# A change to a kernel

A Trainium2 kernel in raw Bass. Each change is traced through the code before it is run; then its result is given, and at the end why.

## The inputs

From the reference program:

~~~python
D_MODEL = 1024
BATCH = 1
SEQ = 256
DEPTH = 1
DEC_BATCH = 8
DEC_SEQ = 8
PAST_LEN = 1024
PAGE_SIZE = 128
HEAD_DIM = 64
MIX_WIDTH = D_MODEL
SB_WIDTH = MIX_WIDTH // 2
DIFF_WIDTH = MIX_WIDTH - SB_WIDTH
SB_HEADS = SB_WIDTH // HEAD_DIM
DIFF_HEADS = DIFF_WIDTH // (2 * HEAD_DIM)
PROJ_WIDTH = 3 * SB_WIDTH + 3 * DIFF_WIDTH
N_EXPERTS = 32
TOP_K = 4
D_FF = D_MODEL
SWIGLU_LIMIT = 7.0
SWIGLU_ALPHA = 1.702
Q_BLOCK = 128
EXPERT_BLOCK = 128
LN_EPS = 1e-5
DEEPNORM_ALPHA = (2.0 * DEPTH) ** 0.25
DEEPNORM_BETA = (8.0 * DEPTH) ** -0.25
NEG_INF = -1e30
kernel_name = "hybrid_sb_diff_moe_deepnorm_step"
~~~

The reference program's inputs, by name, type and shape:

~~~text
x_prompt: float32 [1, 256, 1024]
x_sample: float32 [8, 8, 1024]
cache_sb_k: float32 [1, 80, 128, 8, 64]
cache_sb_v: float32 [1, 80, 128, 8, 64]
cache_diff_k: float32 [1, 80, 128, 4, 2, 64]
cache_diff_v: float32 [1, 80, 128, 4, 128]
page_table: int32 [8, 8]
w_in: float32 [1, 1024, 3072]
lambda_q1: float32 [1, 64]
lambda_k1: float32 [1, 64]
lambda_q2: float32 [1, 64]
lambda_k2: float32 [1, 64]
subln_g: float32 [1, 128]
w_out: float32 [1, 1024, 1024]
ln1_g: float32 [1, 1024]
ln1_b: float32 [1, 1024]
w_router: float32 [1, 1024, 32]
b_router: float32 [1, 32]
w_gate_up: float32 [1, 32, 1024, 2048]
b_gate_up: float32 [1, 32, 2048]
w_down: float32 [1, 32, 1024, 1024]
b_down: float32 [1, 32, 1024]
ln2_g: float32 [1, 1024]
ln2_b: float32 [1, 1024]
~~~

## The kernel

This version passes the check below. Parts that the changes do not touch are left out, as marked.

~~~python
from contextlib import ExitStack
import numpy as np
import concourse.bass as bass
from concourse import mybir
ALU = mybir.AluOpType
ACT = mybir.ActivationFunctionType
AX = mybir.AxisListType
F32 = mybir.dt.float32
I32 = mybir.dt.int32
U32 = mybir.dt.uint32
P = 128
D = 1024
KD = D // P
PROMPT, DEC_B, DEC_T = 256, 8, 8
SAMPLES = DEC_B * DEC_T
TOKENS = PROMPT + SAMPLES
BLOCKS = [(0, 128), (128, 128), (256, 64)]
PROJ = 3 * D
HD = 64
PAST, PAGE = 1024, 128
EXPERTS, TOP_K = 32, 4
SLOTS = 64
MAX_EXTRA = (TOKENS * TOP_K) // SLOTS - 1
GROUP = 4
TABLE_ITEMS = 64
BANK = 512
SLOT = 2048
RING = 12
SEED = 1
LIMIT, SIG_ALPHA = 7.0, 1.702
EPS = 1e-5
DEEP = 2.0 ** 0.25
LAM_INIT = 0.8 - 0.6
Q_SCALE = HD ** -0.5
NEG = -1e30
SLOPES = [2.0 ** (-8.0 * (h + 1) / 4) for h in range(4)]
# ... lines 37 to 43 stand in the diff
CONST_W = _at
def constants():
    t = np.zeros((P, CONST_W), np.float32)
    def put(name, a):
        at, n = CONST[name]
        t[:, at:at + n] = a
    i, j = np.arange(P)[:, None], np.arange(P)[None, :]
# ... lines 51 to 58 left out
    slope = np.array(SLOPES)[group]
    put("sbias", np.where(real, slope * (np.arange(PAST)[None, :] - (PAST + q)), 0.0))
    n = np.arange(120)[None, :] - 56
    own = (n >= 0) & (n < 8)
    put("nbias", np.where(own & (n <= q), slope * (n - q), NEG))
# ... lines 64 to 71 stand in the diff
    return t
class Count:
    def __init__(self, eng, sem):
        self.eng, self.sem, self.n, self.turn = eng, sem, 0, None
    def enter(self, turn, per, start=0):
        self.turn, self.per, self.first, self.start = turn, per, self.n, start
    def leave(self, turns):
        assert self.n - self.first == self.per, (self.sem, self.n - self.first, self.per)
        self.n = self.first + self.per * turns
        self.turn = None
    def wait(self, back=0):
        v = self.n - back
        self.eng.wait_ge(self.sem, v if self.turn is None else self.turn * self.per + (v - self.start * self.per))
    def next(self, k=1):
        self.n += k
        self.wait()
    def mark(self, ins, k=1):
        ins.then_inc(self.sem, k)
        self.n += k
        return self
    def link(self, ins):
        self.mark(ins)
        self.wait()
def decoder_step(nc, a, out, consts, scratch):
# ... lines 96 to 102 stand in the diff
        psum = ctx.enter_context(nc.psum_tensor("psum", [P, 8, BANK], F32))
        top = [0]
        def sem(name):
            return ctx.enter_context(nc.semaphore(name))
        def room(n, at=None):
            start = top[0] if at is None else at
            if at is None:
                top[0] += n
            assert start + n <= 52800, start + n
            return arena[:, start:start + n]
        ring = room(RING * SLOT)
        slot = [ring[:, s * SLOT:(s + 1) * SLOT] for s in range(RING)]
# ... lines 115 to 118 left out
        const = {n: tab[:, at:at + w] for n, (at, w) in CONST.items()}
        ident = const["ident"]
# ... lines 121 to 137 left out
        pool_done = sem("pool_done")
# ... lines 139 to 159 left out
        def load_pages(sp, b, s, pages, reuse=False):
# ... lines 161 to 185 left out
        with nc.Block() as block:
# ... lines 187 to 201 left out
            def _(pe):
# ... lines 203 to 205 left out
                for n, b in enumerate((2, 0, 1)):
                    t0, nt = BLOCKS[b]
# ... lines 208 to 219 left out
                def prompt_columns(b, n, k):
                    col = k * PROJ + n * 512
# ... lines 222 to 243 left out
                def turn(n):
                    b, i = (2, 0, 1)[n // 4], n % 4
                    nt = BLOCKS[b][1]
                    for h in range(4):
                        ins = nc.tensor.transpose(psum[:, 6 + n % 2, h * P:h * P + nt],
                                                  qk_rows[0:nt, b, i * 512 + h * P:i * 512 + (h + 1) * P],
                                                  ident[0:nt, 0:nt])
                    done.mark(ins)
# ... lines 252 to 271 left out
            def projection_copies(eng, me, own):
# ... lines 273 to 279 left out
                for b in (2, 0, 1):
                    t0, nt = BLOCKS[b]
# ... lines 282 to 292 left out
                def copy_turned(n):
                    b, i = (2, 0, 1)[n // 4], n % 4
                    t0, nt = BLOCKS[b]
# ... lines 296 to 299 left out
                    scale = Q_SCALE if i % 2 == 0 else 1.0
# ... lines 301 to 335 left out
            def _(pool):
                nc.gpsimd.memset(q_all, 0.0).then_inc(pool_done, 1)
                acts, dves = Count(pool, act_done), Count(pool, dve_done)
                acts.n, dves.n = 3, 3
                for b in (2, 0):
                    acts.next(3)
                    dves.next(3)
                    for n, what in NEW_ROWS.items():
                        pool.dma_start(out[(what, b)], proj_dst(b, n, slice(0, BLOCKS[b][1]))).then_inc(rows_out, 16)
# ... lines 345 to 349 left out
        soft, stick, prob = room(NKP), room(NKP), room(NKP)
        wT = [room(NCH * P).rearrange("p (k r) -> p k r", k=NCH) for _ in range(2)]
# ... lines 352 to 358 stand in the diff
        Z = [psum[:, 0:2, :].rearrange("p b c -> p (b c)"), psum[:, 2:4, :].rearrange("p b c -> p (b c)")]
        BY_KIND = (4, 7)
# ... lines 361 to 371 left out
        factor_ready = sem("factor_ready")
        mixed = [sem("mixed_sb"), sem("mixed_diff")]
# ... lines 374 to 380 stand in the diff
            return WHO[:j + 1].count(e or WHO[j])
        KEYS, WEIGHTS = ((0, 1, 2, 3, 7, 8, 9, 10), tuple(range(14, 22))), ((4, 5, 6), (11, 12, 13))
# ... lines 383 to 391 left out
        with nc.Block() as block:
            def copy_bank(eng, turn, j):
                eng.wait_ge(turned, turn * TURNS + (j + 1))
                src = psum[:, 5 + j % 2, :]
                y = 0 if j in KEYS[0] + WEIGHTS[0] else 1
                if j in KEYS[y]:
                    n = KEYS[y].index(j)
                    eng.wait_ge(scored, 4 * turn + ((n // 4 + 1) * y + SEED))
                    dst, src = kT[n // 4][:, :, (n % 4) * P:(n % 4 + 1) * P], src.rearrange("p (h k) -> p h k", h=4)
                else:
                    n = WEIGHTS[y].index(j)
                    k0, k1 = 4 * n, min(4 * n + 4, NCH)
                    eng.wait_ge(mixed[y], turn - 1 + SEED)
# ... lines 405 to 407 left out
                else:
                    nc.scalar.activation(dst, src, ACT.Copy).then_inc(copied["act"], 1)
            def banks(me, eng, turn, js):
# ... lines 411 to 413 left out
            def skip(me, eng, turn, js):
                k = sum(WHO[j] == me for j in js)
                if k:
                    before = turn * PER_TURN[me] + so_far(js[0], me) - (WHO[js[0]] == me)
                    eng.wait_ge(copied[me], before + SEED)
                    eng.sem_inc(copied[me], k)
            @block.sync
            def _(sp):
                for n, what in NEW_ROWS.items():
                    sp.dma_start(out[(what, 1)], proj_dst(1, n, slice(0, P))).then_inc(last_rows_out, 16)
# ... lines 424 to 448 left out
            def _(pool):
# ... lines 450 to 465 stand in the diff
                    pe.sem_inc(s, SEED)
                unused = {0: WEIGHTS[0] + WEIGHTS[1], DEC_B: KEYS[0] + KEYS[1]}
                def bank_free(turn, j):
                    last = j - 2
                    while isinstance(turn, int) and last in unused[turn]:
# ... lines 471 to 475 left out
                    pe.wait_ge(copied[e], turn * PER_TURN[e] + (n + SEED))
                def bank_copied(turn, j):
                    pe.wait_ge(copied[WHO[j]], turn * PER_TURN[WHO[j]] + (so_far(j) + SEED))
# ... lines 479 to 490 left out
                def score_keys(b, y):
                    if y == 0:
                        pe.wait_ge(q_ready, b + 1)
                        pe.wait_ge(stick_ready, 2 * b + SEED)
                    else:
                        pe.wait_ge(max_ready, b + SEED)
# ... lines 497 to 644 left out
                def turn(b, first=False):
                    own.enter(b, 4, 0 if first else 1)
                    mine = lambda *js: banks("act", act, b, js)
                    mine(0, 1, 2)
                    if not first:
                        weights(b - 1, 0)
                    mine(3)
                    if first:
                        skip("act", act, b, (4, 5, 6))
                    else:
                        mine(4, 5, 6)
                    mine(7)
                    if not first:
                        weights(b - 1, 1)
                        rows(b - 1, 0)
                    mine(8, 9, 10)
                    if first:
                        skip("act", act, b, (11, 12, 13))
                    else:
                        mine(11, 12, 13)
                    act.wait_ge(z_ready[0], b + 1 + SEED)
                    if first:
                        act.wait_ge(rows_out, 8 * 16)
                        act.wait_ge(last_rows_out, 4 * 16)
                    own.mark(nc.scalar.activation(soft[:, 0:PAST], Z[0], ACT.Abs))
                    own.link(nc.scalar.activation(soft[:, PAST:NK], ZN[0], ACT.Abs))
                    own.link(nc.scalar.activation(soft[:, 0:NK], soft[:, 0:NK], ACT.Exp, scale=-1.0))
                    nc.scalar.activation(soft[:, 0:NK], soft[:, 0:NK], ACT.Ln, bias=1.0).then_inc(log_ready, 1)
                    mine(14, 15, 16)
                    if not first:
                        rows(b - 1, 1)
                    mine(17, 18, 19, 20, 21)
                    own.link(nc.scalar.activation(lam_e[:, 0:1], lam_cols[:, 0:1], ACT.Exp))
# ... lines 678 to 729 left out
            def _(dve):
# ... lines 731 to 764 left out
                        nc.vector.tensor_tensor(prob[:, PAST:NK], ZN[1], own_keys(b, "nbias"), ALU.add
                                                ).then_inc(reduced, 1)
# ... lines 767 to 799 left out
                    own.link(nc.vector.tensor_tensor(soft[:, PAST:NK], soft[:, PAST:NK], own_keys(b, "nmask"), ALU.mult))
# ... lines 801 to 808 left out
                    nc.vector.tensor_tensor(stick[:, PAST:NK], stick[:, PAST:NK], own_keys(b, "nneg"), ALU.add
                                            ).then_inc(stick_ready, 1)
# ... lines 811 to 831 left out
                for u, (y, qb, h0, nh) in enumerate(units):
# ... lines 833 to 856 left out
                    else:
# ... lines 858 to 870 left out
                        own.wait()
# ... lines 872 to 885 left out
                        own.wait()
# ... lines 887 to 892 left out
                        own.wait()
                        dve.sem_inc(p_w[y], 1)
# ... lines 895 to 897 left out
        x1 = room(3 * D).rearrange("p (b d) -> p b d", b=3)
        gates = room(12).rearrange("p (b k) -> p b k", b=3)
        norm_cols = room(64)
# ... lines 901 to 906 stand in the diff
        x1T = room(KD * TOKENS).rearrange("p (k t) -> p k t", k=KD)
        w_route = room(KD * EXPERTS).rearrange("p (k e) -> p k e", k=KD)
        b_route = room(EXPERTS)
# ... lines 910 to 913 left out
        logits = room(EXPERTS)
        picked = room(3 * EXPERTS).rearrange("p (b e) -> p b e", b=3)
# ... lines 916 to 922 stand in the diff
        assert top[0] <= 52800
# ... lines 924 to 930 stand in the diff
        idx8 = small_i[:, 176:200].bitcast(U32).rearrange("p (b k) -> p b k", b=3)
        c_loaded = sem("c_loaded")
        ln_loaded, x1_stored = sem("ln_loaded"), sem("x1_stored")
        order = (2, 0, 1)
# ... lines 935 to 937 left out
        half_moved, var_ready, std_ready, eps_ready = (
            sem("half_moved"), sem("var_ready"), sem("std_ready"), sem("eps_ready"))
        x1_ready, x1_turned, x1_copied, logits_done = (
# ... lines 941 to 948 stand in the diff
        SUM_BANK = (6, 7, 2)
        PROJ_BANK = {0: 4, 1: 0}
        def norm(dve, link, r, nt, n, dst, g, ready, loaded, residual):
            m = n % 3
            stats = norm_cols[0:nt, 36:48].rearrange("p (c s) -> p c s", c=2)
            half = lambda c: slice(c * 512, (c + 1) * 512)
            for c in range(2):
                residual(c)
                link.mark(nc.vector.bn_stats(stats[:, c, :], r[:, half(c)]))
            link.wait()
            mean, var = norm_cols[0:nt, 8 + 2 * m:9 + 2 * m], norm_cols[0:nt, 9 + 2 * m:10 + 2 * m]
            nc.vector.bn_aggr(norm_cols[0:nt, 8 + 2 * m:10 + 2 * m], stats).then_inc(var_ready, 1)
            dve.wait_ge(std_ready, n + 1)
            root = norm_cols[0:nt, 16 + n:17 + n]
            link.link(nc.vector.reciprocal(root, root))
            for c in range(2):
                link.mark(nc.vector.tensor_scalar(r[:, half(c)], r[:, half(c)], mean, root, ALU.subtract, ALU.mult))
            if loaded is not None:
                dve.wait_ge(loaded, 64)
            for c in range(2):
                link.wait()
                link.link(nc.vector.tensor_tensor(r[:, half(c)], r[:, half(c)], ln_rows[0:nt, g, half(c)], ALU.mult))
                nc.vector.tensor_tensor(dst[:, half(c)], r[:, half(c)], ln_rows[0:nt, g + 1, half(c)], ALU.add
                                        ).then_inc(ready, 1)
        with nc.Block() as block:
            @block.sync
            def _(sp):
                for b in order:
                    sp.dma_start(x_again[0:BLOCKS[b][1], b, :], x_dram[b]).then_inc(x_loaded[b], 16)
                sp.dma_start(gain[:, 0:1], a["subln_g"].rearrange("o d -> d o")).then_inc(c_loaded, 16)
                sp.dma_start(w_route, a["w_router"][0].rearrange("(k p) e -> p k e", p=P)).then_inc(c_loaded, 16)
                sp.dma_start(b_route, a["b_router"].to_broadcast([P, EXPERTS])).then_inc(c_loaded, 16)
                for i, n in enumerate(("ln1_g", "ln1_b", "ln2_g", "ln2_b")):
                    sp.dma_start(ln_rows[:, i, :], a[n].to_broadcast([P, D])).then_inc(ln_loaded, 16)
# ... lines 983 to 985 left out
                for n, b in enumerate(order):
                    sp.wait_ge(x1_ready, 2 * n + 2)
                    t0, nt = BLOCKS[b]
# ... lines 989 to 992 left out
            def _(pe):
# ... lines 994 to 1026 left out
                def route(n):
                    t0, nt = BLOCKS[order[n]]
# ... lines 1029 to 1069 left out
            def _(act):
                act.wait_ge(eps_ready, 1)
                for n in range(3):
                    w = min(BANK, 4 * TOKENS - n * BANK)
                    act.wait_ge(sums_done, n + 1)
                    nc.scalar.activation(r_norm[:, n * BANK:n * BANK + w], psum[:, SUM_BANK[n], 0:w], ACT.Ln,
                                         scale=1.0 / P, bias=norm_cols[:, 0:1]).then_inc(root_ready, 1)
                act.wait_ge(root_ready, 3)
                nc.scalar.activation(r_norm, r_norm, ACT.Exp, scale=-0.5).then_inc(root_ready, 1)
                def std(n):
                    nt = BLOCKS[order[n]][1]
                    act.wait_ge(var_ready, n + 1)
                    nc.scalar.activation(norm_cols[0:nt, 16 + n:17 + n], norm_cols[0:nt, 9 + 2 * n:10 + 2 * n], ACT.Sqrt,
                                         bias=norm_cols[0:nt, 0:1]).then_inc(std_ready, 1)
                def copy_x1(n):
                    t0, nt = BLOCKS[order[n]]
# ... lines 1086 to 1098 left out
                for n, b in enumerate(order):
                    nt = BLOCKS[b][1]
                    act.wait_ge(top_ready, n + 1)
                    nc.scalar.activation(gates[0:nt, b, :], top8[0:nt, b, 0:TOP_K], ACT.Exp,
                                         bias=norm_cols[0:nt, 24 + b:25 + b],
                                         accum_out=norm_cols[0:nt, 28 + b:29 + b]).then_inc(gate_ready, 1)
            @block.vector
            def _(dve):
# ... lines 1107 to 1115 left out
                def norm_x1(n):
# ... lines 1117 to 1120 left out
                    def residual(c):
                        cols_ = slice(c * 512, (c + 1) * 512)
# ... lines 1123 to 1144 left out
                        link.mark(nc.vector.tensor_scalar(hot[0:nt, b, k, :], const["slot"][0:nt, 0:EXPERTS],
                                                          which[0:nt, b, k:k + 1], None, ALU.is_equal))
# ... lines 1147 to 1173 left out
                for n, b in enumerate(order):
# ... lines 1175 to 1179 left out
                    link.wait()
                    link.link(nc.vector.tensor_reduce(places[0:nt, :, b, :], hot_tmp[0:nt], AX.X, ALU.add))
                    for k in range(TOP_K):
                        link.mark(nc.vector.tensor_scalar(slot_hot[0:nt, b, k, :], const["slot"][0:nt, :],
                                                          places[0:nt, 0, b, k:k + 1], None, ALU.is_equal))
                        ins = nc.vector.tensor_scalar(item_hot[0:nt, b, k, :], const["slot"][0:nt, 0:TABLE_ITEMS],
                                                      places[0:nt, 1, b, k:k + 1], const["token2"][0:nt, b:b + 1],
                                                      ALU.is_equal, ALU.mult)
                        if k < TOP_K - 1:
                            link.mark(ins)
                    ins.then_inc(places_hot, 1)
                    link.wait()
                link.link(nc.vector.tensor_scalar(started, first_item, const["row"], None, ALU.is_le))
                nc.vector.tensor_reduce(started_col, started, AX.X, ALU.add).then_inc(col_ready, 1)
# ... lines 1194 to 1206 stand in the diff
        top[0] = kept_end
        xg = room(512)
        xgT = room(512)
        bias_row = room(2 * D)
        ones_row = room(SLOTS)
# ... lines 1212 to 1239 stand in the diff
                    body(t)
            with eng.Fori(0, GROUP) as i:
                with eng.If(i < extras):
                    body(i + EXPERTS)
            with eng.If(extras > GROUP):
                with eng.Fori(GROUP, MAX_EXTRA) as i:
# ... lines 1246 to 1256 stand in the diff
                def load_bias(e):
                    sp.dma_start(bias_row[0:1, :], a["b_gate_up"][0, bass.ds(e, 1), :]).then_inc(bias_loaded, 16)
                load_bias(0)
                sp.dma_start(b_down[0:EXPERTS, :], a["b_down"][0]).then_inc(b_down_loaded, 16)
                with sp.Fori(1, EXPERTS) as e:
                    done = sp.value_load(first_i[0:1, bass.ds(e, 1)], min_val=1, max_val=EXPERTS + MAX_EXTRA)
                    for s in range(RING):
                        sp.wait_ge(w_used[s], done)
                        load_weights(sp, e, s)
# ... lines 1266 to 1275 stand in the diff
            def _(pool):
                def gather(t):
                    nc.gpsimd.tensor_copy(idx_now, idx_all[:, bass.ds(t, 1)]).then_inc(idx_copied, 1)
                    pool.wait_ge(idx_copied, t + 1)
                    pool.sem_inc(idx_seen, 1)
# ... lines 1281 to 1309 stand in the diff
                        for h in range(2):
                            col = n * D + h * 512
                            ins = nc.tensor.matmul(psum[64 * h:64 * h + 64, n, :], ones_row[0:1, :],
                                                   bias_row[0:1, col:col + 512], start=True, stop=False)
                    ins.then_inc(bias_used, 1)
                    for k in range(KD):
                        pe.wait_ge(w_loaded[k], loaded)
                        x_k = xgT[:, (k % 4) * P + (k // 4) * 64:(k % 4) * P + (k // 4) * 64 + 64]
                        for n in range(2):
                            for h in range(2):
                                col = n * D + h * 512
# ... lines 1321 to 1331 stand in the diff
                        if r == 0:
                            pe.wait_ge(w_loaded[s], loaded)
                        h_k = hidT[:, (k % 4) * P + (k // 4) * 64:(k % 4) * P + (k // 4) * 64 + 64]
                        for h in range(2):
                            col = r * D + h * 512
                            ins = nc.tensor.matmul(psum[64 * h:64 * h + 64, 4, :], h_k, slot[s][:, col:col + 512],
# ... lines 1338 to 1345 stand in the diff
                                                  ident[0:nt, 0:nt])
                    ins.then_inc(weight_turned, 1)
                    pe.wait_ge(b_down_loaded, 16)
                    pe.wait_ge(weight_copied, 3)
                    for n, b in enumerate(order):
                        nt = BLOCKS[b][1]
                        for c in range(2):
                            if n:
                                pe.wait_ge(base_ready, 2 * (n - 1) + c + 1)
# ... lines 1355 to 1387 stand in the diff
                        nt = BLOCKS[b][1]
# ... lines 1389 to 1407 stand in the diff
                    dve.wait_ge(gate_clamped, t + 1)
                    dve.wait_ge(e_dve, 2 * t + 1)
                    nc.vector.scalar_tensor_tensor(out=up_in, in0=up_in, scalar=1.0, in1=gate_in,
                                                   op0=ALU.add, op1=ALU.mult).then_inc(e_dve, 1)
# ... lines 1412 to 1426 stand in the diff
                                                              None, ALU.mult)
                            else:
                                ins = nc.vector.scalar_tensor_tensor(out=weight[0:nt, b, :], in0=hot[0:nt, b, k, :],
# ... lines 1430 to 1465 stand in the diff
        ((1, DEC_B, DEC_T, 8, HD), "float32"), ((1, DEC_B, DEC_T, 8, HD), "float32"),
# ... lines 1467 to 1470 left out
def build(nc, inputs):
# ... lines 1472 to 1483 left out
    for i, what in enumerate(("sb_k", "sb_v", "diff_k", "diff_v")):
        flat = "a b t h c d -> (a b t) (h c d)" if what == "diff_k" else "a b t h d -> (a b t) (h d)"
        rows = outs[2 + i].rearrange(flat)
# ... lines 1487 to 1494 stand in the diff
    import concourse.bacc as _bacc
# ... lines 1496 to 1500 left out
~~~

## The check

Each version is built for the chip and then run in the instruction-level simulator with its race detector on. The run must end, and the outputs must be finite and agree with the reference within bounds. A version can fail by a data race, a semaphore race, a deadlock, NaN or inf, wrong values, a read of memory that it has not written, or a refusal by the build. The simulator fills memory that was never written with NaN and refuses most reads of bytes that still belong to an earlier tile. The race detector takes semaphore waits and drains, with what follows from them, as order. Queue order serves between TensorE's matmuls and transposes, except in the row-tile case below; on another engine it does not order a compute instruction's write after an earlier compute instruction's read, whatever the distance. It also counts as data races, when nothing orders them, two engines on one PSUM bank and 32-partition quadrant, reads included; two matmuls from different row tiles of one tiling mode into one bank and quadrant; and two Pool instructions in which different Q7 cores both read or both write the same 16 partitions, the cores being counted from each operand's start partition. A wait on an engine's compute instruction covers its earlier compute instructions. Most reads of SBUF or PSUM bytes last written under another tensor's name are refused, padding included.

## Change 1, to the kernel above

~~~diff
--- before.py
+++ after.py
@@ -37,7 +37,7 @@
 CONST = {}
 _at = 0
 for _name, _n in (("ident", P), ("before", P), ("pdist", 256), ("pmask", 256), ("pneg", 256), ("sbias", PAST),
-                  ("nbias", 120), ("nmask", 120), ("nneg", 120), ("slot", P), ("token2", 3),
+                  ("nbias", 120), ("nmask", 120), ("nneg", 120), ("slot", P), ("token2", 3), ("tokens", TOKENS),
                   ("half", 1), ("is_c0", 1), ("is_c1", 1), ("row", 1)):
     CONST[_name] = (_at, _n)
     _at += _n
@@ -64,8 +64,9 @@
     put("nmask", own & (n < q))
     put("nneg", np.where(own & (n < q), 0.0, NEG))
     put("slot", j % SLOTS)
-    put("token2", 2 * (i + np.array([[b[0] for b in BLOCKS]])))
-    put("half", i // 64)
+    put("token2", 2 * (i + np.array([[b[0] for b in BLOCKS]])) + 2)
+    put("tokens", 2 * np.arange(TOKENS)[None, :] + 2)
+    put("half", i // 64 - 2)
     put("is_c0", c == 0)
     put("is_c1", c == 1)
     put("row", i)
@@ -96,7 +97,7 @@
     x_dram = {0: a["x_prompt"][0, 0:128, :], 1: a["x_prompt"][0, 128:256, :],
               2: a["x_sample"].rearrange("b t d -> (b t) d")}
     w_in = a["w_in"][0]
-    x1_dram, y_dram = scratch
+    x1_dram, = scratch
     with ExitStack() as ctx:
         arena = ctx.enter_context(nc.sbuf_tensor("arena", [P, 52800], F32))
         small_i = ctx.enter_context(nc.sbuf_tensor("small_i", [P, 224], I32))
@@ -352,7 +353,6 @@
         q_now = room(2 * P).rearrange("p (y r) -> p y r", y=2)
         o_rows = [room(P) for _ in range(2)]
         o_tmp = room(32).rearrange("p (h q) -> p h q", h=4)
-        zeros = room(D)
         cols = room(64)
         one, neg_max, total, factor, coef, neg_lam, lam_e = (
             cols[:, 0:1], cols[:, 1:9], cols[:, 9:17], cols[:, 17:25], cols[:, 25:26], cols[:, 26:27], cols[:, 27:29])
@@ -374,7 +374,7 @@
         o_copied = [sem("o_sb_copied"), sem("o_diff_copied")]
         o_turned = [sem("o_sb_turned"), sem("o_diff_turned")]
         mix_stored = [sem("sb_stored"), sem("diff_stored")]
-        setup_done, rows_zeroed = sem("setup_done"), sem("rows_zeroed")
+        setup_done = sem("setup_done")
         WHO = ["act" if j in (0, 1, 2, 3, 4, 7, 9, 11, 13, 17, 18, 19, 20, 21) else "dve" for j in range(TURNS)]
         PER_TURN = {e: WHO.count(e) for e in ("act", "dve")}
         def so_far(j, e=None):
@@ -450,16 +450,10 @@
                 pool.wait_ge(rows_out, 8 * 16)
                 pool.wait_ge(last_rows_out, 4 * 16)
                 nc.gpsimd.memset(prob[:, NK:], 0.0).then_inc(pool_done, 1)
-                nc.gpsimd.memset(zeros, 0.0).then_inc(pool_done, 1)
-                pool.wait_ge(pool_done, 3)
-                pool.dma_start(y_dram[EXPERTS * SLOTS:, :].rearrange("(i s) d -> s i d", s=SLOTS),
-                               zeros[0:SLOTS, :].rearrange("p (o d) -> p o d", o=1).to_broadcast([SLOTS, MAX_EXTRA, D])
-                               ).then_inc(rows_zeroed, 16)
                 with pool.Fori(0, DEC_B) as b:
                     pool.wait_ge(z_ready[1], b + SEED)
                     nc.gpsimd.tensor_copy(q_now, q_all[:, bass.ds(b, 1), :, :].rearrange("p b y r -> p (b y) r")
                                           ).then_inc(q_ready, 1)
-                pool.wait_ge(rows_zeroed, 16)
             @block.tensor
             def _(pe):
                 for s in (*z_ready, scored, *mixed, *o_turned):
@@ -901,6 +895,8 @@
         hot = room(12 * EXPERTS).rearrange("p (b k e) -> p b k e", b=3, k=TOP_K)
         weight = room(3 * EXPERTS).rearrange("p (b e) -> p b e", b=3)
         ln_rows = room(4 * D).rearrange("p (n d) -> p n d", n=4)
+        places = room(24).rearrange("p (j b k) -> p j b k", j=2, b=3)
+        slot_token = room(TABLE_ITEMS)
         kept_end = top[0]
         x_again = room(3 * D).rearrange("p (b d) -> p b d", b=3)
         res = room(2 * D).rearrange("p (n d) -> p n d", n=2)
@@ -916,7 +912,6 @@
         rank, sixties, item, at = (room(4 * EXPERTS).rearrange("p (n e) -> p n e", n=4) for _ in range(4))
         end, begin, first_item, started = (room(EXPERTS) for _ in range(4))
         hot_tmp = room(2 * TOP_K * EXPERTS).rearrange("p (j k e) -> p j k e", j=2, k=TOP_K)
-        places = room(24).rearrange("p (j b k) -> p j b k", j=2, b=3)
         slot_hot = room(12 * P).rearrange("p (b k s) -> p b k s", b=3, k=TOP_K)
         item_hot = room(12 * TABLE_ITEMS).rearrange("p (b k i) -> p b k i", b=3, k=TOP_K)
         started_col = room(1)
@@ -924,7 +919,6 @@
         squares, r_norm = x1T.rearrange("p k t -> p (k t)")[:, 0:4 * TOKENS], x1T.rearrange("p k t -> p (k t)")[:, 4 * TOKENS:]
         diffT = mixT[:, 4:8, :].rearrange("p h t -> p (h t)")
         idx_all = small_i[:, 0:64]
-        place_y = small_i[:, 64:76].rearrange("p (b k) -> p b k", b=3)
         count_i, idx_now = small_i[:, 76:77], small_i[:, 77:78]
         first_i = small_i[:, 80:112]
         started_i = small_i[:, 112:176]
@@ -941,8 +935,8 @@
             sem("x1_ready"), sem("x1_turned"), sem("x1_copied"), sem("logits_done"))
         top_ready, gate_ready, logits_read, picked_ready = (
             sem("top_ready"), sem("gate_ready"), sem("logits_read"), sem("picked_ready"))
-        ranked, places_hot, table_done, col_ready, col_turned, idx_ready = (
-            sem("ranked"), sem("places_hot"), sem("table_done"), sem("col_ready"), sem("col_turned"), sem("idx_ready"))
+        ranked, places_hot, table_done, col_ready, col_turned = (
+            sem("ranked"), sem("places_hot"), sem("table_done"), sem("col_ready"), sem("col_turned"))
         dve_link, f_link = sem("dve_link"), sem("final_link")
         one_col = ones[:, 0:1]
         links = []
@@ -1194,13 +1188,8 @@
                 link.mark(nc.vector.tensor_copy(count_i, end[:, EXPERTS - 1:EXPERTS]))
                 link.mark(nc.vector.tensor_copy(first_i, first_item))
                 dve.wait_ge(table_done, 1)
-                nc.vector.tensor_scalar(idx_all, psum[:, 2, 0:TABLE_ITEMS], const["half"], None, ALU.add
-                                        ).then_inc(idx_ready, 1)
-                for rows_, b0, b1 in ((P, 0, 2), (SAMPLES, 2, 3)):
-                    ins = nc.vector.scalar_tensor_tensor(
-                        out=place_y[0:rows_, b0:b1, :], in0=places[0:rows_, 1, b0:b1, :], scalar=float(SLOTS),
-                        in1=places[0:rows_, 0, b0:b1, :], op0=ALU.mult, op1=ALU.add)
-                    link.mark(ins)
+                link.mark(nc.vector.tensor_scalar(idx_all, psum[:, 2, 0:TABLE_ITEMS], const["half"], 0.0, ALU.add, ALU.max))
+                link.mark(nc.vector.tensor_copy(slot_token, psum[:, 2, 0:TABLE_ITEMS]))
                 dve.wait_ge(col_turned, 1)
                 link.mark(nc.vector.tensor_scalar(started_i[0:1, :], psum[0:1, 4, 0:TABLE_ITEMS], 16.0, None, ALU.mult))
                 links.append(link.n)
@@ -1212,28 +1201,33 @@
         gate_in, up_in, sig, hid, hidT, y_rows = (room(512) for _ in range(6))
         b_down, weightT = room(D), room(3 * P).rearrange("p (b t) -> p b t", b=3)
         base = room(3 * D).rearrange("p (b d) -> p b d", b=3)
-        gate_diag = room(8 * P).rearrange("p (b k t) -> p b k t", b=2, k=TOP_K)
+        scatter = room(TOKENS)
+        item_gate = room(3 * TABLE_ITEMS).rearrange("p (b i) -> p b i", b=3)
+        gate_tmp = room(TOP_K * TABLE_ITEMS).rearrange("p (k i) -> p k i", k=TOP_K)
         assert top[0] <= 52800
         b_down_loaded, weight_ready, weight_turned, weight_copied, bias_done, base_ready = (
             sem("b_down_loaded"), sem("weight_ready"), sem("weight_turned"), sem("weight_copied"), sem("bias_done"),
             sem("base_ready"))
         gathered, bias_loaded, xg_turned, xg_copied = (sem("gathered"), sem("bias_loaded"), sem("xg_turned"), sem("xg_copied"))
-        bias_used, hid_ready, hid_turned, hid_copied, y_copied, y_stored = (
-            sem("bias_used"), sem("hid_ready"), sem("hid_turned"), sem("hid_copied"), sem("y_copied"), sem("y_stored"))
+        bias_used, hid_ready, hid_turned, hid_copied, y_copied = (
+            sem("bias_used"), sem("hid_ready"), sem("hid_turned"), sem("hid_copied"), sem("y_copied"))
         idx_seen = sem("idx_seen")
         w_used = [sem(f"w_used{s}") for s in range(RING)]
         gate_clamped, sig_ready, ones_ready, e_dve, idx_copied = (
             sem("gate_clamped"), sem("sig_ready"), sem("ones_ready"), sem("e_dve"), sem("idx_copied"))
+        base_set, scatter_ready, combined, drained = (
+            sem("base_set"), sem("scatter_ready"), sem("combined"), sem("drained"))
         def warm(n):
             for _ in range(n):
                 nc.tensor.matmul(psum[:, 7, :], ident, tab[:, 0:BANK], start=True, stop=True)
         def items(eng, body, midway=None):
             extras = eng.value_load(count_i[0:1, 0:1], min_val=0, max_val=MAX_EXTRA)
+            body(0, first=True)
             if midway is None:
-                with eng.Fori(0, EXPERTS) as t:
+                with eng.Fori(1, EXPERTS) as t:
                     body(t)
             else:
-                with eng.Fori(0, EXPERTS // 4) as t:
+                with eng.Fori(1, EXPERTS // 4) as t:
                     body(t)
                 midway()
                 with eng.Fori(EXPERTS // 4, EXPERTS) as t:
@@ -1246,11 +1240,8 @@
                     with eng.If(i < extras):
                         body(i + EXPERTS)
             return extras
-        picks = ring[:, 0:12 * D].rearrange("p (j d) -> p j d", j=12)
-        picked_up = [sem(f"picked_up{b}") for b in range(3)]
         y_ready, y_out = sem("y_ready"), sem("y_out")
-        combined = sem("combined")
-        COMBINED_BANK = (0, 3)
+        PART = ((5, 6), (7, 2), (0, 1))
         with nc.Block() as block:
             @block.sync
             def _(sp):
@@ -1266,10 +1257,10 @@
                         if s == 0:
                             sp.wait_ge(bias_used, done)
                             load_bias(e)
-                for n, b in enumerate(order):
+                for b in range(3):
                     for c in range(2):
                         cols_ = slice(c * 512, (c + 1) * 512)
-                        sp.wait_ge(y_ready, 2 * n + c + 1)
+                        sp.wait_ge(y_ready, 2 * b + c + 1)
                         sp.dma_start(out[("y", b)][:, cols_], base[0:BLOCKS[b][1], b, cols_]).then_inc(y_out, 16)
                 sp.wait_ge(y_out, 6 * 16)
             @block.gpsimd
@@ -1281,29 +1272,32 @@
                     pool.indirect_dma_start(xg, None, x1_dram,
                                             bass.IndirectOffsetOnAxis(ap=idx_now, axis=0)).then_inc(gathered, 16)
                 gather(0)
-                def body(t):
+                def body(t, first=False):
                     pool.wait_ge(xg_turned, t + 1)
                     gather(t + 1)
-                extras = items(pool, body)
-                pool.wait_ge(y_stored, 32 * extras + 32 * EXPERTS + SEED)
-                pool.sem_inc(idx_seen, 1)
-                for b in order:
-                    nt = BLOCKS[b][1]
-                    for k in range(TOP_K):
-                        pool.indirect_dma_start(picks[0:nt, 4 * b + k, :], None, y_dram, bass.IndirectOffsetOnAxis(
-                            ap=place_y[0:nt, b, k:k + 1], axis=0)).then_inc(picked_up[b], 16)
+                items(pool, body)
             @block.tensor
             def _(pe):
+                pe.sem_inc(combined, SEED)
                 def turn(t):
                     pe.wait_ge(gathered, 16 * t + 16)
                     for c in range(4):
                         ins = nc.tensor.transpose(psum[:, 2, c * P:(c + 1) * P], xg[:, c * P:(c + 1) * P], ident)
                     ins.then_inc(xg_turned, 1)
+                def scatter_rows(b):
+                    t0, nt = BLOCKS[b]
+                    for h in range(2):
+                        r = slice(64 * h, 64 * h + 64)
+                        ins = nc.tensor.matmul(psum[0:nt, PART[b][h], :], scatter[r, t0:t0 + nt], y_rows[r, :],
+                                               start=True, stop=True)
+                    ins.then_inc(combined, 1)
                 warm(2)
                 turn(0)
                 pe.wait_ge(ones_ready, 1)
-                def body(t):
+                def body(t, first=False):
                     pe.wait_ge(xg_copied, t + 1)
+                    if not first:
+                        pe.wait_ge(drained, 3 * t + (SEED - 3))
                     loaded = pe.value_load(started_i[0:1, bass.ds(t, 1)], min_val=16, max_val=16 * EXPERTS)
                     pe.wait_ge(bias_loaded, loaded)
                     for n in range(2):
@@ -1321,11 +1315,17 @@
                                 ins = nc.tensor.matmul(psum[64 * h:64 * h + 64, n, :], x_k, slot[k][:, col:col + 512],
                                                        start=False, stop=(k == KD - 1))
                         ins.then_inc(w_used[k], 1)
-                    turn(t + 1)
+                    if not first:
+                        pe.wait_ge(y_copied, t)
+                        pe.wait_ge(scatter_ready, t)
+                        scatter_rows(0)
+                        scatter_rows(1)
                     pe.wait_ge(hid_ready, t + 1)
                     for c in range(4):
                         ins = nc.tensor.transpose(psum[:, 3, c * P:(c + 1) * P], hid[:, c * P:(c + 1) * P], ident)
                     ins.then_inc(hid_turned, 1)
+                    if not first:
+                        scatter_rows(2)
                     pe.wait_ge(hid_copied, t + 1)
                     for k in range(KD):
                         s, r = KD + k // 2, k % 2
@@ -1338,8 +1338,12 @@
                                                    start=(k == 0), stop=(k == KD - 1))
                         if r == 1:
                             ins.then_inc(w_used[s], 1)
+                    if not first:
+                        pe.wait_ge(drained, 3 * t + (SEED - 1))
+                    turn(t + 1)
                 def bias():
                     pe.wait_ge(weight_ready, 1)
+                    pe.wait_ge(drained, 3 * (EXPERTS // 4 - 1) + SEED)
                     for b in range(3):
                         nt = BLOCKS[b][1]
                         ins = nc.tensor.transpose(psum[0:EXPERTS, 7, b * P:b * P + nt], weight[0:nt, b, :],
@@ -1355,33 +1359,28 @@
                             nc.tensor.matmul(psum[0:nt, 5 + c, :], weightT[0:EXPERTS, b, 0:nt],
                                              b_down[0:EXPERTS, c * 512:(c + 1) * 512], start=True, stop=True
                                              ).then_inc(bias_done, 1)
-                items(pe, body, bias)
-                pe.wait_ge(base_ready, 6)
-                pe.wait_ge(picked_up[order[0]], 64)
-                warm(5)
-                for b in range(2):
-                    pe.wait_ge(picked_up[b], 64)
-                    for c in range(2):
-                        for k in range(TOP_K):
-                            ins = nc.tensor.matmul(psum[:, COMBINED_BANK[b] + c, :], gate_diag[:, b, k, :],
-                                                   picks[:, 4 * b + k, c * 512:(c + 1) * 512],
-                                                   start=(k == 0), stop=(k == TOP_K - 1))
-                        ins.then_inc(combined, 1)
+                    pe.wait_ge(base_ready, 6)
+                extras = items(pe, body, bias)
+                pe.wait_ge(drained, 3 * extras + (3 * EXPERTS + SEED - 3))
+                pe.wait_ge(y_copied, extras + EXPERTS)
+                pe.wait_ge(scatter_ready, extras + EXPERTS)
+                pe.wait_ge(xg_copied, extras + (EXPERTS + 1))
+                for b in range(3):
+                    scatter_rows(b)
             @block.scalar
             def _(act):
-                act.sem_inc(y_stored, SEED)
-                def body(t):
+                for b in range(3):
+                    nt = BLOCKS[b][1]
+                    nc.scalar.activation(base[0:nt, b, :], x1[0:nt, b, :], ACT.Copy, scale=DEEP).then_inc(base_set, 1)
+                def body(t, first=False):
                     act.wait_ge(gate_clamped, t + 1)
                     nc.scalar.activation(sig, gate_in, ACT.Sigmoid, scale=SIG_ALPHA).then_inc(sig_ready, 1)
                     act.wait_ge(hid_turned, t + 1)
                     nc.scalar.activation(hidT, psum[:, 3, :], ACT.Copy).then_inc(hid_copied, 1)
                     act.wait_ge(w_used[RING - 1], t + 1)
-                    act.wait_ge(y_stored, 32 * t + SEED)
+                    if not first:
+                        act.wait_ge(combined, 3 * t + SEED)
                     nc.scalar.activation(y_rows, psum[:, 4, :], ACT.Copy).then_inc(y_copied, 1)
-                    act.wait_ge(y_copied, t + 1)
-                    for h in range(2):
-                        act.dma_start(y_dram[bass.ds(t * SLOTS, SLOTS), h * 512:(h + 1) * 512],
-                                      y_rows[64 * h:64 * h + 64, :]).then_inc(y_stored, 16)
                 def copy_weights():
                     act.wait_ge(weight_turned, 1)
                     for b in range(3):
@@ -1389,19 +1388,44 @@
                         nc.scalar.activation(weightT[0:EXPERTS, b, 0:nt], psum[0:EXPERTS, 7, b * P:b * P + nt], ACT.Copy
                                              ).then_inc(weight_copied, 1)
                 items(act, body, copy_weights)
-                for n, b in enumerate(order):
+                for b in range(3):
                     nt = BLOCKS[b][1]
-                    act.wait_ge(var_ready, 3 + n + 1)
-                    nc.scalar.activation(norm_cols[0:nt, 19 + n:20 + n], norm_cols[0:nt, 9 + 2 * n:10 + 2 * n], ACT.Sqrt,
+                    act.wait_ge(var_ready, 3 + b + 1)
+                    nc.scalar.activation(norm_cols[0:nt, 19 + b:20 + b], norm_cols[0:nt, 9 + 2 * b:10 + 2 * b], ACT.Sqrt,
                                          bias=norm_cols[0:nt, 0:1]).then_inc(std_ready, 1)
             @block.vector
             def _(dve):
+                dve.sem_inc(drained, SEED)
                 nc.vector.memset(ones_row[0:1, :], 1.0).then_inc(ones_ready, 1)
+                link = Count(dve, dve_link)
+                link.n = links[0]
                 def copy_x(t):
                     dve.wait_ge(xg_turned, t + 1)
                     nc.vector.tensor_copy(xgT, psum[:, 2, :]).then_inc(xg_copied, 1)
+                def drain(b, col):
+                    nt = BLOCKS[b][1]
+                    banks = PART[b]
+                    at_once = 2 if banks[1] == banks[0] + 1 else 1
+                    for h in range(0, 2, at_once):
+                        r = base[0:nt, b, h * 512:(h + at_once) * 512].rearrange("p (h d) -> p h d", h=at_once)
+                        ins = nc.vector.scalar_tensor_tensor(out=r, in0=psum[0:nt, banks[h]:banks[h] + at_once, :],
+                                                             scalar=item_gate[0:nt, b, col], in1=r,
+                                                             op0=ALU.mult, op1=ALU.add)
+                    return ins
                 copy_x(0)
-                def body(t):
+                for b in order:
+                    nt = BLOCKS[b][1]
+                    link.link(nc.vector.reciprocal(norm_cols[0:nt, 32 + b:33 + b], norm_cols[0:nt, 28 + b:29 + b]))
+                    link.link(nc.vector.tensor_scalar(gates[0:nt, b, :], gates[0:nt, b, :],
+                                                      norm_cols[0:nt, 32 + b:33 + b], None, ALU.mult))
+                    for k in range(TOP_K):
+                        link.mark(nc.vector.tensor_scalar(gate_tmp[0:nt, k, :], const["slot"][0:nt, 0:TABLE_ITEMS],
+                                                          places[0:nt, 1, b, k:k + 1], gates[0:nt, b, k:k + 1],
+                                                          ALU.is_equal, ALU.mult))
+                    link.wait()
+                    link.link(nc.vector.tensor_reduce(item_gate[0:nt, b, :], gate_tmp[0:nt].rearrange("p k i -> p i k"),
+                                                      AX.X, ALU.add))
+                def body(t, first=False):
                     dve.wait_ge(w_used[KD - 1], t + 1)
                     nc.vector.tensor_scalar(gate_in, psum[:, 0, :], LIMIT, None, ALU.min).then_inc(gate_clamped, 1)
                     nc.vector.tensor_scalar(up_in, psum[:, 1, :], LIMIT, -LIMIT, ALU.min, ALU.max).then_inc(e_dve, 1)
@@ -1412,15 +1436,20 @@
                     dve.wait_ge(e_dve, 2 * t + 2)
                     dve.wait_ge(sig_ready, t + 1)
                     nc.vector.tensor_tensor(hid, up_in, sig, ALU.mult).then_inc(hid_ready, 1)
+                    if first:
+                        dve.wait_ge(base_set, 3)
+                    else:
+                        for b in range(3):
+                            dve.wait_ge(combined, 3 * t + (b + SEED - 2))
+                            if b == 0:
+                                dve.wait_ge(drained, 3 * t + (SEED - 3))
+                            drain(b, bass.ds(t - 1, 1)).then_inc(drained, 1)
+                    nc.vector.tensor_scalar(scatter, const["tokens"], slot_token[:, bass.ds(t, 1)], None, ALU.is_equal
+                                            ).then_inc(scatter_ready, 1)
                     copy_x(t + 1)
                 def residuals():
-                    link = Count(dve, dve_link)
-                    link.n = links[0]
                     for b in order:
                         nt = BLOCKS[b][1]
-                        link.link(nc.vector.reciprocal(norm_cols[0:nt, 32 + b:33 + b], norm_cols[0:nt, 28 + b:29 + b]))
-                        link.link(nc.vector.tensor_scalar(gates[0:nt, b, :], gates[0:nt, b, :],
-                                                          norm_cols[0:nt, 32 + b:33 + b], None, ALU.mult))
                         for k in range(TOP_K):
                             if k == 0:
                                 ins = nc.vector.tensor_scalar(weight[0:nt, b, :], hot[0:nt, b, 0, :], gates[0:nt, b, 0:1],
@@ -1430,36 +1459,26 @@
                                                                      scalar=gates[0:nt, b, k:k + 1], in1=weight[0:nt, b, :],
                                                                      op0=ALU.mult, op1=ALU.add)
                             link.link(ins)
-                            if b < 2:
-                                link.mark(nc.vector.tensor_scalar(gate_diag[:, b, k, :], ident, gates[:, b, k:k + 1], None,
-                                                                  ALU.mult))
-                    link.wait()
                     dve.sem_inc(weight_ready, 1)
+                    dve.wait_ge(drained, 3 * (EXPERTS // 4 - 1) + SEED)
                     for n, b in enumerate(order):
                         nt = BLOCKS[b][1]
                         for c in range(2):
                             cols_ = slice(c * 512, (c + 1) * 512)
                             dve.wait_ge(bias_done, 2 * n + c + 1)
-                            nc.vector.scalar_tensor_tensor(out=base[0:nt, b, cols_], in0=x1[0:nt, b, cols_], scalar=DEEP,
-                                                           in1=psum[0:nt, 5 + c, :], op0=ALU.mult, op1=ALU.add
-                                                           ).then_inc(base_ready, 1)
-                items(dve, body, residuals)
+                            nc.vector.tensor_tensor(base[0:nt, b, cols_], base[0:nt, b, cols_], psum[0:nt, 5 + c, :],
+                                                    ALU.add).then_inc(base_ready, 1)
+                    dve.wait_ge(base_ready, 6)
+                extras = items(dve, body, residuals)
                 link = Count(dve, f_link)
-                for n, b in enumerate(order):
+                dve.wait_ge(drained, 3 * extras + (3 * EXPERTS + SEED - 3))
+                for b in range(3):
                     nt = BLOCKS[b][1]
-                    r = base[0:nt, b, :]
                     def residual(c):
-                        cols_ = slice(c * 512, (c + 1) * 512)
-                        if b < 2:
-                            dve.wait_ge(combined, 2 * b + c + 1)
-                            link.link(nc.vector.tensor_tensor(r[:, cols_], r[:, cols_], psum[:, COMBINED_BANK[b] + c, :], ALU.add))
-                        else:
-                            dve.wait_ge(picked_up[b], 64)
-                            for k in range(TOP_K):
-                                link.link(nc.vector.scalar_tensor_tensor(
-                                    out=r[:, cols_], in0=picks[0:nt, 4 * b + k, cols_], scalar=gates[0:nt, b, k:k + 1],
-                                    in1=r[:, cols_], op0=ALU.mult, op1=ALU.add))
-                    norm(dve, link, r, nt, 3 + n, r, 2, y_ready, None, residual)
+                        if c == 0:
+                            dve.wait_ge(combined, 3 * extras + (3 * EXPERTS + b + SEED - 2))
+                            link.link(drain(b, bass.ds(extras + (EXPERTS - 1), 1)))
+                    norm(dve, link, base[0:nt, b, :], nt, 3 + b, base[0:nt, b, :], 2, y_ready, None, residual)
 OUTS = [((1, PROMPT, D), "float32"), ((DEC_B, DEC_T, D), "float32"),
         ((1, 1, PROMPT, 8, HD), "float32"), ((1, 1, PROMPT, 8, HD), "float32"),
         ((1, 1, PROMPT, 4, 2, HD), "float32"), ((1, 1, PROMPT, 4, 2 * HD), "float32"),
@@ -1487,8 +1506,7 @@
         for b in range(2):
             out[(what, b)] = rows[b * 128:b * 128 + 128, :]
         out[(what, 2)] = outs[6 + i].rearrange(flat)
-    scratch = (nc.dram_tensor("x1_rows", (2 * TOKENS, D // 2), F32, kind="Internal").ap(),
-               nc.dram_tensor("expert_rows", ((EXPERTS + MAX_EXTRA) * SLOTS, D), F32, kind="Internal").ap())
+    scratch = (nc.dram_tensor("x1_rows", (2 * TOKENS, D // 2), F32, kind="Internal").ap(),)
     decoder_step(nc, a, out, consts, scratch)
     return arrays
 def kernel(**inputs):
~~~

### Trace

1. The diff in order.
- Constants: `tokens` (320 columns) is added, `token2` gains 2, `half` becomes i//64 - 2.
- `y_dram`, `zeros`, `rows_zeroed`, two Pool instructions and the wait at 3 on `pool_done` go.
- `places` moves into kept space and `slot_token` (64) is new there. `place_y` and `idx_ready` go.
- The table read gains a max with 0 and a second copy into `slot_token`.
- `gate_diag` (1024) is replaced by `scatter` 320, `item_gate` 192 and `gate_tmp` 256. `items` peels trip 0.
- Pool loses its picks. PE gains `scatter_rows` and moves `turn(t + 1)`. ACT presets `base` and stops storing. DVE gains `drain`, gate work and `scatter`.
- The tail follows file order b = 0, 1, 2.

2. Encoding. An item's slot holds 2·token + 2, or 0 when empty. On a partition p, `half` is -2 for p < 64 and -1 above, so a filled slot gives 2·token + h. An empty slot gives -2 or -1, and the max makes it 0, a legal row of x1. `tokens` holds 2·t + 2, so `scatter[p, t]` is 1 only where slot p's token is t. An empty slot matches nothing, since the smallest constant is 2. `slot` is j % 64, so both partition halves carry the same 64 slots. Values stay under 642, exact in fp32.

3. Operands of the table read. `tensor_scalar(idx_all, psum..., const["half"], 0.0, ALU.add, ALU.max)` mixes a pointer and an immediate, with one PSUM input. `slot_token` is copied from the same bank 2 before later work overwrites it. Both are marked on `link`. `idx_ready` vanishes; its waiter could only be in omitted lines, and the printed Pool body has none. The two Blocks are separate, and `idx_all` was read in the later Block without a printed wait before.

4. Space. Kept space grows by 24 + 64, the table by 320. The last phase trades 1024 for 768. Net growth is 408 - 256 = 152 floats there. The phase before it grows by 320 + 64 = 384 floats. The total cannot be formed from the printed lines. `zeros` frees 1024 in the attention phase.

5. `pool_done`: marks are `q_all`, `prob` pad and formerly `zeros`. Could another engine wait at 3? Such a line would be omitted; the only printed wait at 3 is the removed one, which served the DMA.

6. First trip on PE. `turn(0)` fills bank 2 and `body(0, first=True)` waits on `xg_copied` 1, then bias matmuls to banks 0 and 1, then the weights. With first, no scatter. Hid transposes go to bank 3, down to bank 4, then `turn(1)` writes bank 2. The bank was read by `copy_x(0)`, covered by `xg_copied` 1. DVE then reaches `copy_x(1)` after `xg_turned` 2. DVE between `hid` and it has only `base_set` and `scatter`, so there is no cycle.

7. Trip t = 1 on PE. `drained >= 3 + SEED - 3 = 1`, met by the seed alone: before trip 0's drains there are none. Banks 0 and 1 are read by DVE gate/up clamps of trip 0, and `hid_ready` 1 was waited on, later in DVE order than both clamps. Then scatter 0 goes to banks 5 and 6, scatter 1 to 7 and 2. Bank 2 held xg of turn(1): `xg_copied >= 2` was waited on. Scatter 2 goes to banks 0 and 1: DVE must have read gate and up, and `hid_ready` t + 1 is waited on before it. Then `drained >= 3 + SEED - 1 = 3`: seed plus two drains, so bank 2 is drained before `turn(2)`. Trip 2 requires `drained >= 6 + SEED - 3 = 4`, all three drains of trip 1, before banks 0 and 1 are rewritten. These counts agree.

8. DVE trip t = 1: `combined >= 3 + b + SEED - 2`, so b = 0 gives 2, one real scatter. Correct. `drained >= 3 + SEED - 3 = 1` for b = 0 orders the `base` read-modify-write; at t = 2 it is 4, all three earlier drains. The `base_set` wait is in first, and covers later trips on the same engine. `scatter` rewriting at trip t follows `combined` 3t + SEED + 0 (b = 2 wait), so all reads of scatter ended. `scatter_ready` at trip t is t + 1, and PE at trip t waits t, which is trip t - 1's matrix. Correct.

9. ACT trip 1: `w_used[11] >= 2`, then `combined >= 3 + SEED = 4`, so the old `y_rows` are consumed. PE issues scatter 2 before the down matmuls of trip 1, so no cycle. PE waiting `y_copied >= 1` covers trip 0's rows. PE overwrites bank 4 at trip 1 after `y_copied` 1. Slots 0 to 63 of `y_rows` hold columns 0–511 and partitions 64–127 hold the second half, matching r for h.

10. Row tiles: are two matmuls from different row tiles in one bank and quadrant? `scatter[r, ...]` with r at 0 uses rows 0–63 and writes `PART[b][0]`; h = 1 uses rows 64–127 and writes `PART[b][1]`. Across b, row tile 0 writes 5, 7, 0 and row tile 64 writes 6, 2, 1. Neighbours are other matmuls: the K = 1 bias matmuls run on row tile 0 and write banks 0 and 1, while scatter 2 left a row-64 tile in bank 1. These are ordered by `drained` before the next trip, since DVE drained after `combined`. Bank 2's transposes are K = 128, and follow the drained wait. For nt = 64 (b = 2) the tile mode is 64 × 64, with the same argument. Bank 3 and bank 4 keep their own users. `warm` writes bank 7, before trip 0, with full rows, and scatter 1 of trip 1 at bank 7 is row tile 0. Full K = 128 is a different mode, and between them lie waits such as `hid_ready`, which descend from later PE completions; a wait on a later PE instruction covers the earlier one.

11. `drain` for b = 1: banks (7, 2), not adjacent, so `at_once` = 1 and two instructions, with only the last incremented; a wait on it covers the first. For b = 0 and 2, in0 is `[nt, 2, 512]` and r is `[nt, 2, 512]`, matched. For b = 1 in0 is `[nt, 1, 512]`, matched. One PSUM input, one SBUF scalar, start partition 0. The Trainium skill's PSUM page limits a matmul to a bank but reports that trn2 engine reads may span several.

12. Bank 2 at trip t: `copy_x(t)` read it in the prior trip, and scatter 1 waited on `xg_copied >= t + 1`. In the drain, ACT reads 3 and 4 only. Bank 7: the `bias` transposes write it at midway after `drained >= 3·7 + SEED = 22`: trips 1..7 give 21 drains plus the seed. Correct. Bias matmuls use 5 and 6, also drained. At t = 8 scatter 0 writes 5 and 6 after `base_ready` 6, and bank 7 after ACT's copies, which PE waited on through `weight_copied`. The old `base_ready` waits inside bias remain.

13. Gate work on DVE before trip 0: `link.n = links[0]`, read at this Block; `gates` and column 28 + b come from the previous Block. Writing `norm_cols[32+b]` then reading uses `link.link`. `gate_tmp` is reused over b: the reduce is linked before the next b's writes. It sits before trip 0's clamps on DVE, after `copy_x(0)`; before those clamps PE needs from DVE only `ones_ready` 1 and `xg_copied` 1. `residuals` now calls `link.link(ins)` through the closure `link`. Is `link` captured? `residuals` no longer assigns it, so it resolves to the outer `_` variable, which is rebound to `Count(dve, f_link)` only after `items` returns. Midway runs inside `items`, with the right counter.

14. `item_gate` columns: `gate_tmp[k, i]` = (slot column i == item) · gate; i runs 0..63 and items reach at most 50. `item_gate[b, t-1]` gives the gate of each token for item t - 1. One token cannot appear twice in one item, since experts differ. Rows nt..127 for b = 2 are unused.

15. The extras loop: `body(i + EXPERTS)` has `bass.ds(t - 1, 1)` and `3 * t + ...` as expressions, with t a register sum. PE trip 31 → 32 continues the counts. With If skipped, counts stay proportional to processed trips, since extras are contiguous. The tail: N = 32 + extras trips. Drains so far are 3(N - 1); the wait is 3·extras + 96 + SEED - 3, equal. `combined` for b is 3N + b + SEED - 2, that is seed + 3(N-1) + b + 1. Correct. The column is N - 1. `xg_copied >= N + 1` precedes bank 2 reuse. Banks 0 and 1 were read before `scatter_ready` N.

16. Tail norm. `norm` uses n = 3 + b and `norm_cols[16+n]` = 19 + b; ACT reads 9 + 2b and writes column 19 + b, matching m = b. `residual(c)` drains once for c = 0 over all 1024 columns, `link.link` then waits, and bn_stats follows for each half. The drains of b = 1 have a first half unmarked, but the wait on the second covers it. `stats` reuse over b is guarded by the std chain. `y_ready` 2b + c + 1 matches sync's new order. `link.wait()` inside `norm` counts `f_link`: marks are consistent.

17. NaN exposure. `scatter` times `y_rows` is 0 · y for empty slots, so `y_rows` must be finite everywhere: empty slots gather row 0 or a real row, hence finite. `y_rows` covers 128 partitions, written whole by ACT. `xg` at `t + 1` gathers beyond the last: `idx_all` column N ≤ 51 exists.

18. Pool's last gather of item N is completed, since PE's `turn(N)` waits on it. Pool no longer waits on `idx_seen`; the line `pool.sem_inc(idx_seen, 1)` stays inside gather. `gathered` is awaited by PE. Trip t's gather overwrites `idx_now` while the previous gather is done, through `xg_turned`.

19. Base. ACT writes `base[0:nt, b, :]` = DEEP·x1, and midway adds the bias in place after `drained` 22. `dve.wait_ge(base_ready, 6)` orders it before trip 8's drain. The tail for b = 2 uses 64 rows. The ring slots are no longer overwritten by picks, which removes a hazard.

20. Forecast: every count closes in the first, middle and last trips. The riskiest new access is scatter 1 into bank 2, shared with the gathered-row transposes; `pe.wait_ge(xg_copied, t + 1)` closes its entry and `drained` at 3t + SEED - 1 its exit. What remains open is space and an omitted user of a changed constant.

Verdict before the run: it passes the check (chance of passing: 77 in 100).

### Result

The version passed the check. It also gave the right result on a Trainium2 chip.

## Why change 1 passed

A near version failed with a data race:

~~~text
PsumBankConflict: PSUM bank conflict (core 0): PE WRITE(psum) and the earlier DVE READ(psum) both use PSUM bank 2, partitions 0-31, and nothing orders them: the earlier instruction is DVE instruction #783 and engine PE is only synchronized with DVE instructions through #782.
Prior Instruction I-4238 : DVE TensorCopy wait:S[xg_turned]>=R[DVE_tmp_4235] out=[dt.float32@arena_set+38331:[[52800, 128], [1, 512]]] in=[dt.float32@psum_set+1024:[[4096, 128], [1, 512]]]  update:S[xg_copied]++1
[cut]
~~~

From that version to this one:

~~~diff
--- before.py
+++ after.py
@@ -1365,4 +1365,5 @@
                 pe.wait_ge(y_copied, extras + EXPERTS)
                 pe.wait_ge(scatter_ready, extras + EXPERTS)
+                pe.wait_ge(xg_copied, extras + (EXPERTS + 1))
                 for b in range(3):
                     scatter_rows(b)
~~~

The easiest place to break is the tail, where the last item's rows are scattered outside the loop. `PART` gives block 1 the banks 7 and 2, and bank 2 also holds the transposes of `turn(N)`, with N = extras + 32, which `copy_x(N)` reads on DVE.

Inside the loop, `pe.wait_ge(xg_copied, t + 1)` opens each trip. The tail has no such opening. Its wait `pe.wait_ge(scatter_ready, extras + EXPERTS)` reaches only the `scatter` write, and on DVE `copy_x(t + 1)` comes directly after it. The passing version adds `pe.wait_ge(xg_copied, extras + (EXPERTS + 1))`. The copies are `copy_x(0)` to `copy_x(N)`, so N + 1 in all, and this wait covers the last.

The near version lacks only that line. Its message fits: a DVE TensorCopy reads psum from element 1024, which is bank 2, and updates `xg_copied`. It is #783, while PE is synchronized only through #782, likely the `scatter` write. The PE write is not printed in full; it is likely the second matmul of `scatter_rows(1)`.

The deciding rule is in the check's text and the message: two engines on one PSUM bank and quadrant need an order. The PSUM page says that such a collision on trn2 raises an error and spoils data. The chip run of the passing version gave the right result; no chip run of the near version is shown.

The trace in hindsight. Step 15 decided it, with "`xg_copied >= N + 1` precedes bank 2 reuse"; steps 7 and 12 close the same bank inside the loop.

Two statements are false. Step 11: "PSUM page ... reports that trn2 engine reads may span several". That page does not report it; the Advanced Engine Details page does. Step 18: "Pool no longer waits on `idx_seen`". The removed line is the increment `pool.sem_inc(idx_seen, 1)`; no printed line waits on that semaphore.

Steps 3, 4 and 5 left doubts over unprinted lines: a waiter on `idx_ready`, the space total, and a waiter on `pool_done`. The pass settles them for the checker.

To carry over. When a loop's last work is peeled into a tail that reuses a PSUM bank, check that some wait ahead of the reuse, such as one that opened a trip, has a count that reaches the bank's last reader rather than the instruction just before it.
